# A change to a kernel

A Trainium2 kernel in Tile. Each change is traced through the code before it is run; then its result is given, and at the end why.

## The inputs

From the reference program:

~~~python
D_MODEL = 1024
BATCH = 1
SEQ = 1024
DEPTH = 1
MEM_LEN = 256
MIX_W = 512
N_BRANCH = 3
CONV_K = 3
SB_HEADS = 8
SB_HEAD_DIM = MIX_W // SB_HEADS
SB_BLOCK = 128
RWKV_HEADS = 8
RWKV_HEAD = MIX_W // RWKV_HEADS
DECAY_LORA = 64
ICLR_LORA = 64
GATE_LORA = 128
VRES_LORA = 32
DECAY_SCALE = math.exp(-0.5)
CA_HEADS = 4
CA_HEAD_DIM = D_MODEL // CA_HEADS
FFN_DIM = 2816
FFN_CONV_K = 3
RMS_EPS = 1e-6
GN_EPS = 64e-5
CONV_COLS = 3 * MIX_W
SB_COLS = 3 * MIX_W
GATE_COLS = N_BRANCH * D_MODEL
RWKV_COLS = 3 * MIX_W + DECAY_LORA + ICLR_LORA + GATE_LORA
COMB_COLS = CONV_COLS + SB_COLS + GATE_COLS + RWKV_COLS
OFF_SB = CONV_COLS
OFF_GATE = OFF_SB + SB_COLS
OFF_RWKV = OFF_GATE + GATE_COLS
kernel_name = "hybrid_gated_conv_stickbreak_rwkv7_block"
_drawn_inputs = setup_inputs
def setup_inputs(seed: int = 0) -> dict:
    key = jax.random.key(seed)
    ks = iter(jax.random.split(key, 48))
    def nrm(shape, scale):
        return jax.random.normal(next(ks), shape, jnp.float32) * scale
    def gain(shape):
        return 1.0 + nrm(shape, 0.02)
    L, Lv, D, W, F = DEPTH, DEPTH - 1, D_MODEL, MIX_W, FFN_DIM
    return {
        "x": nrm((BATCH, SEQ, D), 1.0),
        "mem": nrm((BATCH, MEM_LEN, D), 1.0),
        "norm_mix": gain((L, D)),
        "w_comb": nrm((L, D, COMB_COLS), D ** -0.5),
        "conv_w": nrm((L, CONV_K, W), 0.5),
        "mu_rwkv": jax.random.uniform(next(ks), (L, RWKV_COLS), jnp.float32),
        "w0": 0.5 + nrm((L, W), 0.5),
        "w_lora": nrm((L, DECAY_LORA, W), 0.1),
        "a0": nrm((L, W), 0.3),
        "a_lora": nrm((L, ICLR_LORA, W), 0.1),
        "g_lora": nrm((L, GATE_LORA, W), GATE_LORA ** -0.5),
        "k_k": 1.0 + nrm((L, W), 0.1),
        "k_a": 1.0 + nrm((L, W), 0.1),
        "r_k": nrm((L, RWKV_HEADS, RWKV_HEAD), 0.1),
        "lnx_w": gain((L, W)),
        "lnx_b": nrm((L, W), 0.02),
        "w_vres": nrm((Lv, D, VRES_LORA), D ** -0.5),
        "mu_vres": jax.random.uniform(next(ks), (Lv, VRES_LORA), jnp.float32),
        "v0": nrm((Lv, W), 0.3),
        "v_lora": nrm((Lv, VRES_LORA, W), 0.1),
        "branch_proj": nrm((L, N_BRANCH, W, D), W ** -0.5),
        "gate_b": nrm((L, N_BRANCH, D), 0.01),
        "w_mix_out": nrm((L, D, D), D ** -0.5),
        "norm_ca": gain((L, D)),
        "norm_mem": gain((L, D)),
        "ca_wq": nrm((L, D, D), D ** -0.5),
        "ca_wkv": nrm((L, D, 2 * D), D ** -0.5),
        "ca_wo": nrm((L, D, D), D ** -0.5),
        "norm_ffn": gain((L, D)),
        "ffn_up": nrm((L, D, 2 * F), D ** -0.5),
        "ffn_conv_w": nrm((L, FFN_CONV_K, 2 * F), 0.5),
        "ffn_conv_b": nrm((L, 2 * F), 0.02),
        "ffn_down": nrm((L, F, D), F ** -0.5),
        "norm_final": gain((D,)),
    }
def setup_inputs(seed=0):
    import zlib
    import numpy as np
    out = dict(_drawn_inputs(seed))
    spreads = {}
    factors = {'norm_mix': 2.794,
     'k_k': 8.0,
     'lnx_w': 8.0,
     'lnx_b': 8.0,
     'gate_b': 8.0,
     'norm_ca': 8.0,
     'norm_mem': 8.0,
     'norm_ffn': 5.396,
     'ffn_conv_b': 5.024,
     'norm_final': 2.842}
    for name, (base, spread) in spreads.items():
        noise = np.random.default_rng([zlib.crc32(name.encode()), seed]).standard_normal(out[name].shape)
        drawn = base * np.exp(spread * noise) if base else spread * noise
        out[name] = jnp.asarray(drawn.astype(out[name].dtype))
    for name, factor in factors.items():
        out[name] = (out[name] * factor).astype(out[name].dtype)
    return out
~~~

## The kernel

This version passes the check below. Parts that the changes do not touch are left out, as marked.

~~~python
import math
from contextlib import ExitStack
import concourse.bass as bass
import concourse.tile as tile
from concourse import mybir
from concourse.masks import make_identity
F32 = mybir.dt.float32
F32R = mybir.dt.float32r
AF = mybir.ActivationFunctionType
ALU = mybir.AluOpType
PSUM = bass.MemoryType.PSUM
DRAM = bass.MemoryType.DRAM
P = 128
D = 1024
T = 1024
KD = D // P
W = 512
MEM = 256
FF = 2816
NF = FF // P
NT = T // P
# ... lines 22 to 24 left out
OFF_SB = 3 * W
OFF_GATE = 6 * W
OFF_RWKV = OFF_GATE + 3 * D
SEG = 256
NSEG = T // SEG
CH = 64
CPS = SEG // CH
RIGHT = "right"
# ... lines 33 to 41 stand in the diff
POOL_T = ("t1", "t3", "t4")
AHEAD_TILES = 2
GROUPS = (2, 2, 3, 3, 3, 4, 4)
def hybrid_block(tc, A, out):
    nc = tc.nc
    v_, s_, g_, pe = nc.vector, nc.scalar, nc.gpsimd, nc.tensor
    dma = nc.sync.dma_start
    root = ExitStack()
    class Lined:
        def __init__(self, inner):
            self.inner = inner
        def tile(self, shape, dtype, **kw):
            if math.prod(shape[1:]) % LINE:
                kw["padded_shape"] = [shape[0], -(-shape[1] // LINE) * LINE]
            return self.inner.tile(shape, dtype, **kw)
    def pool(stack, name, bufs=1, space=None, side=None):
        kw = dict(name=name, bufs=bufs)
        if side is not None:
            kw["side"] = side
        if space is not None:
            kw["space"] = space
        if space is not DRAM:
            kw["reuse_waits"] = "tile"
        made = stack.enter_context(tc.tile_pool(**kw))
        return Lined(made) if space is None else made
    def f32(ap):
        return ap.bitcast(F32)
    with root:
        edge = root.enter_context(tc.tile_pool(name="edge", bufs=1, side=RIGHT))
        v_.memset(edge.tile([P, EDGE], F32, name="edge"), 0.0)
        const = pool(root, "const")
        pd = pool(root, "pd", 2, PSUM)
        pq = pool(root, "pq", 4, PSUM)
        dram = pool(root, "dram", 1, DRAM)
        def PD():
            return pd.tile([P, 1024], F32, name="pd")
        def PQ():
# ... lines 79 to 84 stand in the diff
        bon_d = dram.tile([P, 4, T], F32, name="bon_d")
        g_d = dram.tile([P, 4, T], F32, name="g_d")
        mk_d = dram.tile([P, 8, MEM], F32, name="mk_d")
        h_d = dram.tile([NT, P, D], F32, name="h_d")
        hid_d = dram.tile([NF, P, T], F32, name="hid_d")
        mv_d = dram.tile([P, 2, D], F32, name="mv_d")
        ident = const.tile([P, P], F32, name="ident")
        make_identity(nc, ident)
        mix = ExitStack()
        mcon = pool(mix, "mconst")
# ... lines 95 to 98 left out
        gm = mcon.tile([P, P], F32, name="gm")
        g_.memset(gm, 1.0)
        for r0 in (0, 64):
# ... lines 102 to 140 left out
        def col(name, j):
            return prm[:, OF[name] + j:OF[name] + j + 1]
# ... lines 143 to 163 left out
        def norm_T(pl, xts, gb, hi, lo, ahead=1, on_pool=()):
            ready = []
            for i in range(len(xts) + ahead):
# ... lines 167 to 182 left out
                for b in range(2):
                    ps = PQ()
                    for j in range(4):
                        pe.transpose(out=ps[:, j * P:(j + 1) * P],
                                     in_=xs[:, (4 * b + j) * P:(4 * b + j + 1) * P],
                                     identity=ident)
# ... lines 189 to 192 left out
        def split_tile(pl, src, shape, lo_e="dve", tag="w", parts=2, rbufs=3):
            lo = pl.tile(shape, F32R, name=tag + "l")
            hi = pl.tile(shape, F32R, name=tag + "h")
            n = shape[1] // parts
            for q in range(parts):
                sl = slice(q * n, (q + 1) * n)
                raw = pl.tile([P, n] + list(shape[2:]), F32, name=tag + "r", bufs=rbufs)
                with tc.high_priority(offset=400):
                    dma(raw, src[:, sl])
                with tc.high_priority(offset=100):
                    s_.copy(hi[:, sl], raw)
                    (v_ if lo_e == "dve" else g_).tensor_tensor(lo[:, sl], raw, f32(hi[:, sl]),
                                                                ALU.subtract)
            return hi, lo
        def dense_fm(ps, wh, wl, xh, xl, nk, kw, half_outer=False):
            def three(k, h):
                o = ps[:, h * 512:(h + 1) * 512]
                pe.matmul(o, wh(k), xh(k, h), start=k == 0, stop=False)
                pe.matmul(o, wh(k), xl(k, h), start=False, stop=False)
                pe.matmul(o, wl(k), xh(k, h), start=False, stop=k == nk - 1)
            if half_outer:
                for h in range(2):
                    for k in range(nk):
                        three(k, h)
            else:
                for k in range(nk):
                    for h in range(2):
                        o = ps[:, h * 512:(h + 1) * 512]
                        pe.matmul(o, wh(k), xh(k, h), start=k == 0, stop=False)
                        pe.matmul(o, wh(k), xl(k, h), start=False, stop=False)
# ... lines 223 to 228 stand in the diff
        xn_lo = xnp.tile([P, KD, T], F32R, name="xn_lo")
        w_comb = A["w_comb"][0].rearrange("(k p) c -> p k c", p=P)
        def proj(pl, c0, half_outer=False, **kw):
            wh, wl = split_tile(pl, w_comb[:, :, c0:c0 + P], [P, KD, P], **kw)
            ps = PD()
            dense_fm(ps, lambda k: wh[:, k, :], lambda k: wl[:, k, :],
                     lambda k, h: xn_hi[:, k, h * 512:(h + 1) * 512],
                     lambda k, h: xn_lo[:, k, h * 512:(h + 1) * 512], KD, None, half_outer)
            return ps
        wf = pool(mix, "wf", 2)
        mst = ExitStack()
        mnp = pool(mst, "memn", side=RIGHT)
        mT = mnp.tile([P, KD, MEM], F32R, name="mT_hi")
        mTl = mnp.tile([P, KD, MEM], F32R, name="mT_lo")
        with ExitStack() as st:
            sp = pool(st, "start")
            xts = [sp.tile([P, D], F32, name="xt", bufs=8) for _ in range(NT)]
# ... lines 246 to 261 left out
        with ExitStack() as st:
            wp = wf
            kp = pool(st, "kp", 1)
# ... lines 265 to 269 left out
            def stacked(r0, tag):
                hi = kp.tile([P, W], F32R, name=tag + "h")
# ... lines 272 to 283 left out
            bmr = kp.tile([P, P], F32R, name="bmr")
# ... lines 285 to 295 left out
            xl = shifted(12, 12, "r", half_outer=True)
# ... lines 297 to 299 left out
            for x, r0 in ((xw, 0), (xa, 64)):
                src = xl[r0:r0 + 64, :]
                s_.copy(x[r0:r0 + 64, :], src)
                v_.tensor_tensor(x[64 - r0:128 - r0, :], src, f32(x[r0:r0 + 64, :]), ALU.subtract)
            xg = shifted(13, 13, "r", half_outer=True)
            s_.activation(xg, xg, AF.Sigmoid)
            xgh = kp.tile([P, T], F32R, name="rkh")
            xgl = kp.tile([P, T], F32R, name="rkl")
            s_.copy(xgh, xg)
            v_.tensor_tensor(xgl, xg, f32(xgh), ALU.subtract)
            def small(use, *terms):
                for h in range(2):
                    tk = slice(h * 512, (h + 1) * 512)
                    ps = PQ()
                    for i, (w, x) in enumerate(terms):
                        pe.matmul(ps, w, x[:, tk], start=i == 0, stop=i == len(terms) - 1)
                    use(tk, ps)
            for p in range(4):
                cs_ = slice(p * P, (p + 1) * P)
                gt = kp.tile([P, T], F32, name="gt", bufs=2)
# ... lines 320 to 325 stand in the diff
                small(lambda t, ps: s_.activation(sg[:, t], ps, AF.Sigmoid, bias=col("w0", p)),
                      (ww[0][:, cs_], xw), (ww[1][:, cs_], xw))
                a = kp.tile([P, T], F32, name="a", bufs=2)
                small(lambda t, ps: s_.activation(a[:, t], ps, AF.Sigmoid, bias=col("a0", p)),
                      (wa[0][:, cs_], xa), (wa[1][:, cs_], xa))
                cs = kp.tile([P, T], F32, name="cs")
                v_.tensor_tensor_scan(cs, rm, sg, 0.0, ALU.mult, ALU.add)
                v_.tensor_tensor(sg, cs, sg, ALU.subtract)
                s_.activation(sg, sg, AF.Exp, scale=-DS)
                Pt = kp.tile([P, T], F32, name="Pt")
                s_.activation(Pt, cs, AF.Exp, scale=-DS)
                s_.activation(cs, cs, AF.Exp, scale=DS)
                v_.tensor_copy(PC[:, p, :], Pt.rearrange("p (c t) -> p c t", t=CH)[:, :, CH - 1])
                AR = kp.tile([P, 16, 2, CH], F32, name="AR")
                BK = kp.tile([P, 16, 2, CH], F32, name="BK")
# ... lines 341 to 346 stand in the diff
                for hf in range(2):
                    ps = PQ()
                    for q in range(4):
                        tt = 4 * hf + q
                        pe.transpose(out=ps[:, q * P:(q + 1) * P], in_=kkr[:, tt * P:(tt + 1) * P],
                                     identity=ident)
                    sq = kp.tile([P, 8, 64], F32, name="sq", bufs=2)
                    s_.activation(sq.rearrange("p a t -> p (a t)"), ps, AF.Square)
                    v_.reduce_sum(out=nv[:, 8 * hf:8 * hf + 8], in_=sq, axis=AX)
                nr = kp.tile([P, 16], F32, name="nr", bufs=2)
                s_.activation(nr, nv, AF.Sqrt)
                v_.tensor_scalar(nr, nr, 1e-30, None, ALU.max)
                ni = kp.tile([P, 16], F32, name="ni", bufs=2)
                v_.reciprocal(ni, nr)
                v_.tensor_tensor(ni, nv, ni, ALU.mult)
                v_.tensor_tensor(nr, nr, ni, ALU.add)
# ... lines 363 to 365 left out
                for hf in range(2):
                    ps = PQ()
                    for q in range(4):
                        tt = 4 * hf + q
                        pe.transpose(out=ps[:, q * P:(q + 1) * P],
                                     in_=bc[:, 2 * tt:2 * tt + 2, :].rearrange("p a b -> p (a b)"),
                                     identity=ident)
# ... lines 373 to 375 left out
                g_.tensor_tensor(kkr, kkr, a, ALU.mult)
                v_.scalar_tensor_tensor(BK[:, :, 0, :], c3(kkr), -1.0, c3(cs), ALU.mult, ALU.mult)
                v_.tensor_scalar(a, a, -1.0, col("k_a", p), ALU.add, ALU.mult)
                v_.scalar_tensor_tensor(k, a, 1.0, k, ALU.add, ALU.mult)
                g_.tensor_tensor(BK[:, :, 1, :], c3(k), c3(cs), ALU.mult)
# ... lines 381 to 383 left out
                g_.tensor_tensor(AR[:, :, 1, :], c3(r), c3(Pt), ALU.mult)
                dma(AR_d[:, :, p].rearrange("s p c x t -> p s (c x t)"),
                    AR.rearrange("p (s c) x t -> p s (c x t)", s=NSEG))
                rk = kp.tile([P, T], F32, name="bc")
                v_.scalar_tensor_tensor(rk, r, col("r_k", p), k, ALU.mult, ALU.mult)
                rkh = kp.tile([P, T], F32R, name="rkh")
                rkl = kp.tile([P, T], F32R, name="rkl")
                s_.copy(rkh, rk)
# ... lines 392 to 422 stand in the diff
            ps = PD()
            o = ps[:, 0:MEM]
            for k in range(KD):
                pe.matmul(o, wh[:, k, :], mT[:, k, :], start=k == 0, stop=False)
                pe.matmul(o, wh[:, k, :], mTl[:, k, :], start=False, stop=False)
                pe.matmul(o, wl[:, k, :], mT[:, k, :], start=False, stop=k == KD - 1)
            t = ftp.tile([P, T], F32, name="ft")
            s_.copy(t[:, 0:MEM], o)
            dma(mk_d[:, c, :], t[:, 0:MEM])
        def mem_v_tile(c):
            cs = slice(D + c * 256, D + (c + 1) * 256)
            w2 = [split_tile(wf, wkv[:, 4 * b:4 * b + 4, cs], [P, 4, 256], lo_e="pool")
                  for b in range(2)]
            ps = PD()
            for m in range(2):
                o = ps[:, m * 256:(m + 1) * 256]
                mc = slice(m * P, (m + 1) * P)
                for k in range(KD):
                    wh, wl = w2[k // 4]
                    pe.matmul(o, mT[:, k, mc], wh[:, k % 4, :], start=k == 0, stop=False)
                    pe.matmul(o, mT[:, k, mc], wl[:, k % 4, :], start=False, stop=False)
                    pe.matmul(o, mTl[:, k, mc], wh[:, k % 4, :], start=False, stop=k == KD - 1)
# ... lines 445 to 459 stand in the diff
            v_.memset(S, 0.0)
            def group_norm(yt, t0):
                tk = slice(t0, t0 + P)
                mn = rp.tile([P, 8], F32, name="mn", bufs=2)
                v_.reduce_sum(out=mn, in_=yt, axis=AX)
                v_.tensor_scalar(mn, mn, 1.0 / 64, None, ALU.mult)
                v_.tensor_tensor(yt, yt, mn[:, :, None].to_broadcast([P, 8, 64]), ALU.subtract)
# ... lines 467 to 470 left out
                v_.tensor_scalar(nv, nv, 1.0 / 64, GN_EPS, ALU.mult, ALU.add)
                nr = rsqrt(rp, nv, 8)
                v_.tensor_tensor(yt, yt, nr[:, :, None].to_broadcast([P, 8, 64]), ALU.mult)
                ps = PQ()
                for pr in range(4):
                    pe.transpose(out=ps[:, pr * P:(pr + 1) * P],
                                 in_=yt[:, 2 * pr:2 * pr + 2, :].rearrange("p a b -> p (a b)"),
                                 identity=ident)
                bon = rp.tile([P, 4, P], F32, name="bon")
                dma(bon, bon_d[:, :, tk])
                gt = rp.tile([P, 4, P], F32, name="gt")
                dma(gt, g_d[:, :, tk])
                z = rp.tile([P, 4, P], F32, name="z")
                for pr in range(4):
                    s_.activation(z[:, pr, :], ps[:, pr * P:(pr + 1) * P], AF.Identity,
                                  scale=col("lnx_w", pr), bias=col("lnx_b", pr))
# ... lines 487 to 489 left out
            def prepare(s):
# ... lines 491 to 498 left out
                for c in range(CPS):
                    for hf in range(2):
                        ps = PQ()
                        for q in range(4):
                            r0, pr = 64 * hf, q
# ... lines 504 to 572 left out
            def chunk(s, c, seg, v3, S, yt):
# ... lines 574 to 597 left out
                X = rp.tile([64, 8, 64], F32, name="X")
# ... lines 599 to 612 left out
                po = PQ()
# ... lines 614 to 619 left out
                r0 = 64 * (c % 2)
# ... lines 621 to 623 left out
            for _ in solve(0, seg, inv):
                pass
            combine(seg, *inv)
            for s in range(NSEG):
                v3 = values(s)
                nxt, inv = None, []
                steps = iter(())
                if s + 1 < NSEG:
                    nxt = prepare(s + 1)
                    steps = solve(s + 1, nxt, inv)
                for c in range(CPS):
                    if c % 2 == 0:
                        yt = rp.tile([P, 8, 64], F32, name="yt", bufs=2)
                    S = chunk(s, c, seg, v3, S, yt)
                    for _ in range(SOLVE_STEPS):
                        next(steps, None)
                    if c % 2 == 1:
                        group_norm(yt, s * SEG + (c - 1) * CH)
# ... lines 642 to 714 stand in the diff
                elif n == 640:
                    cuts = [(0, 384), (384, 640)]
                else:
                    cuts = [(0, 512), (512, n)]
                for c0, c1 in cuts:
                    ps = PQ()
                    o = ps[:, 0:c1 - c0]
                    pe.matmul(o, qh[:, i * P:(i + 1) * P], ks[:, c0:c1], start=True, stop=False)
                    pe.matmul(o, ql[:, i * P:(i + 1) * P], ks[:, c0:c1], start=False, stop=True)
                    e = min(c1, n)
                    s_.activation(Z[:, c0:e], ps[:, 0:e - c0], AF.Sigmoid)
                    s_.activation(B[:, c0:e], ps[:, 0:e - c0], AF.Sigmoid, scale=-1.0)
                if i % 2 == 0:
                    g_.memset(Z[:, n:n + P], 0.0)
                for t, fv in ((Z, 0.0), (B, 1.0)):
                    g_.affine_select(out=t[:, n - P:n], in_=t[:, n - P:n],
                                     compare_op=ALU.is_gt, fill=fv, base=0,
                                     pattern=[[-1, P]], channel_multiplier=1)
                v_.tensor_tensor_scan(B[:, 0:n][:, ::-1], B[:, 0:n][:, ::-1],
# ... lines 734 to 741 stand in the diff
                        for i2 in range(2):
                            pe.transpose(out=ps[:, j2 * 256 + i2 * P:j2 * 256 + i2 * P + P],
                                         in_=Zs[i2][:, j * P:(j + 1) * P], identity=ident)
                    ah = sp.tile([P, 512], F32R, name="ah", bufs=3)
# ... lines 746 to 751 stand in the diff
                        sl = slice(j2 * 256, j2 * 256 + 256)
# ... lines 753 to 758 stand in the diff
                v_.tensor_tensor(yo[a0:a0 + 64, m * 256:(m + 1) * 256],
                                 po[a0:a0 + 64, 0:256], tp[a0:a0 + 64], ALU.add)
# ... lines 761 to 770 stand in the diff
                        Zs = []
# ... lines 772 to 805 stand in the diff
            for i in order:
                ps = PD()
                tk = slice(i * P, (i + 1) * P)
                for k in range(n):
                    (ah, al), (wh, wl) = acts[k], ws[k]
                    for c in range(2):
                        cs = slice(c * 512, (c + 1) * 512)
                        pe.matmul(ps[:, cs], ah[:, tk], wh[:, cs], start=k == 0, stop=False)
                        pe.matmul(ps[:, cs], ah[:, tk], wl[:, cs], start=False, stop=False)
                    for c in range(2):
                        cs = slice(c * 512, (c + 1) * 512)
                        pe.matmul(ps[:, cs], al[:, tk], wh[:, cs], start=False, stop=k == n - 1)
                if add:
                    v_.tensor_tensor(h[i], ps, h[i], ALU.add)
                else:
                    with tc.high_priority(offset=600):
# ... lines 822 to 843 stand in the diff
                v_.tensor_tensor(ml, gt, f32(mh), ALU.subtract)
                return mh, ml
            acts = [merged(0), merged(1)]
            for j in range(0, KD, 2):
                if j + 2 < KD:
                    acts += [merged(j + 2), merged(j + 3)]
                accumulate(wp, acts[:2], [A["w_mix_out"][0, k * P:(k + 1) * P, :]
                                          for k in (j, j + 1)])
                acts = acts[2:]
        mrg.close()
        mix.close()
        with ExitStack() as st:
            wp = pool(st, "wc", 2)
            s3 = ExitStack()
            hnp = pool(s3, "hn", side=RIGHT)
            hh = hnp.tile([P, KD, T], F32R, name="hn_hi")
            hl = hnp.tile([P, KD, T], F32R, name="hn_lo")
# ... lines 861 to 870 left out
            def q_proj(hd):
                q = []
                for dt in range(2):
                    c = 2 * hd + dt
                    wh, wl = split_tile(wp, wq[:, :, c * P:(c + 1) * P], [P, KD, P], rbufs=1)
# ... lines 876 to 880 left out
                    qh = ap.tile([P, T], F32R, name="qh")
                    ql = ap.tile([P, T], F32R, name="ql")
# ... lines 883 to 886 left out
            def attend(hd, q):
# ... lines 888 to 905 left out
                def softmax(i2):
                    ps = PQ()
                    e = cp.tile([P, 512], F32, name="e", bufs=2)
                    for x in range(2):
                        tk = slice((2 * i2 + x) * P, (2 * i2 + x + 1) * P)
                        oo = ps[:, x * 256:(x + 1) * 256]
                        for dt in range(2):
                            qh, ql = q[dt]
# ... lines 914 to 920 left out
                    for x in range(2):
                        sl = slice(x * 256, (x + 1) * 256)
                        s_.activation(e[:, sl], ps[:, sl], AF.Exp, scale=1.0 / 16,
                                      bias=mx[:, x:x + 1], accum_out=sm[:, x:x + 1])
# ... lines 925 to 929 left out
                def turn(i2, e, pT):
                    ps = PQ()
                    for m in range(2):
                        for x in range(2):
                            pe.transpose(out=ps[:, m * 256 + x * P:m * 256 + (x + 1) * P],
                                         in_=e[:, x * 256 + m * P:x * 256 + (m + 1) * P],
                                         identity=ident)
                    p3 = ps.rearrange("p (m t) -> p m t", m=2)
                    sl = slice(i2 * 256, (i2 + 1) * 256)
                    s_.copy(pT[0][:, :, sl], p3)
                    v_.tensor_tensor(pT[1][:, :, sl], p3, f32(pT[0][:, :, sl]), ALU.subtract)
# ... lines 941 to 953 left out
                for i2 in range(4):
                    if i2 % 2 == 0:
                        pT = [cp.tile([P, 2, 512], F32R, name=f"pT{x}") for x in range(2)]
                    nxt = softmax(i2 + 1) if i2 < 3 else None
# ... lines 958 to 973 left out
            X = {n: [xc.tile([P, 4, 512], F32R, name=f"{n}{x}") for x in range(2)]
# ... lines 975 to 983 left out
            def put(n, src, q):
                hi, lo = (x[:, :, q * P:(q + 1) * P] for x in X[n])
# ... lines 986 to 989 left out
            def operands(i):
                with tc.high_priority(offset=100):
                    xs = normed(i)
                for b in range(2):
                    ps = PQ()
                    for j in range(4):
                        pe.transpose(out=ps[:, j * P:(j + 1) * P],
                                     in_=xs[:, (4 * b + j) * P:(4 * b + j + 1) * P],
                                     identity=ident)
# ... lines 999 to 1018 left out
            wpt = [wp.tile([P, 2, 4, P], F32R, name="wp", bufs=10)]
# ... lines 1020 to 1030 left out
                t = wpt.pop() if wpt else wp.tile([P, 2, 4, P], F32R, name="wp", bufs=10)
# ... lines 1032 to 1147 left out
~~~

## The check

Each version is built for the chip and then run in the instruction-level simulator with its race detector on. The run must end, and the outputs must be finite and agree with the reference within bounds. A version can fail by a data race, a semaphore race, a deadlock, NaN or inf, wrong values, a read of memory that it has not written, or a refusal by the build. The simulator fills memory that was never written with NaN and refuses most reads of bytes that still belong to an earlier tile. Tile gives a tile its slot at its first write; tiles of one tag take their slots in the order in which the code first writes them, while other ready work may be reordered; a deadlock over slots is found when the kernel is built. The race detector takes semaphore waits and drains, with what follows from them, as order. Queue order serves between TensorE's matmuls and transposes, except in the row-tile case below; on another engine it does not order a compute instruction's write after an earlier compute instruction's read, whatever the distance. It also counts as data races, when nothing orders them, two engines on one PSUM bank and 32-partition quadrant, reads included; two matmuls from different row tiles of one tiling mode into one bank and quadrant; and two Pool instructions in which different Q7 cores both read or both write the same 16 partitions, the cores being counted from each operand's start partition. A wait on an engine's compute instruction covers its earlier compute instructions. Most reads of SBUF or PSUM bytes last written under another tensor's name are refused, padding included.

## Change 1, to the kernel above

~~~diff
--- before.py
+++ after.py
@@ -33,9 +33,8 @@
 LINE = 64
 EDGE = 24
 AX = mybir.AxisListType.X
-FILL = "gm" * 12 + "g" * 12 + "cccc"
-FILL_R = 24
-FILL_S = 5
+FILL = "gm" * 12
+FILL_S = ("pcpgpcgg", "pcpgpcgg", "pgpgpgggg")
 SOLVE_STEPS = 11
 MERGE = (0, 2, 1)
 POOL_X = (4, 5, 6, 7)
@@ -79,6 +78,7 @@
             return pq.tile([P, 512], F32, name="pq")
         gate_d = dram.tile([3, KD, P, T], F32, name="gate_d")
         y_d = dram.tile([3, P, 4, T], F32, name="y_d")
+        acc_d = dram.tile([2, KD, P, T], F32, name="acc_d")
         AR_d = dram.tile([NSEG, P, 4, CPS, 2, CH], F32, name="AR_d")
         BK_d = dram.tile([NSEG, P, 4, CPS, 2, CH], F32, name="BK_d")
         v_d = dram.tile([P, 4, T], F32, name="v_d")
@@ -223,6 +223,22 @@
                     for h in range(2):
                         o = ps[:, h * 512:(h + 1) * 512]
                         pe.matmul(o, wl(k), xh(k, h), start=False, stop=k == nk - 1)
+        def run_all(steps):
+            while True:
+                try:
+                    next(steps)
+                except StopIteration as end:
+                    return end.value
+        def dense_steps(ps, wh, wl, xh, xl, nk):
+            for k in range(nk):
+                for h in range(2):
+                    o = ps[:, h * 512:(h + 1) * 512]
+                    pe.matmul(o, wh(k), xh(k, h), start=k == 0, stop=False)
+                    pe.matmul(o, wh(k), xl(k, h), start=False, stop=False)
+                for h in range(2):
+                    o = ps[:, h * 512:(h + 1) * 512]
+                    pe.matmul(o, wl(k), xh(k, h), start=False, stop=k == nk - 1)
+                yield k
         xst = ExitStack()
         xnp = pool(xst, "xn", side=RIGHT)
         xn_hi = xnp.tile([P, KD, T], F32R, name="xn_hi")
@@ -320,6 +336,7 @@
                 small(lambda t, ps: s_.copy(gt[:, t], ps),
                       (gwh[:, cs_], xgh), (gwh[:, cs_], xgl), (gwl[:, cs_], xgh))
                 dma(g_d[:, p, :], gt)
+            bonus = []
             for p in range(4):
                 cs_ = slice(p * P, (p + 1) * P)
                 sg = kp.tile([P, T], F32, name="sg")
@@ -341,6 +358,8 @@
                 def c3(t):
                     return t.rearrange("p (c t) -> p c t", t=CH)
                 k = shifted(4 + p, 4 + p, "k")
+                if bonus:
+                    bonus.pop()()
                 kkr = kp.tile([P, T], F32, name="kkr")
                 s_.activation(kkr, k, AF.Identity, scale=col("k_k", p))
                 nv = kp.tile([P, 16], F32, name="nv", bufs=2)
@@ -392,31 +411,80 @@
                 v_.tensor_tensor(rkl, rk, f32(rkh), ALU.subtract)
                 vv = shifted(8 + p, 8 + p, "v")
                 dma(v_d[:, p, :], vv)
-                bon = kp.tile([P, T], F32, name="gt", bufs=2)
-                small(lambda t, ps: v_.tensor_tensor(bon[:, t], ps, vv[:, t], ALU.mult),
-                      (bmr, rkh), (bmr, rkl))
-                dma(bon_d[:, p, :], bon)
+                def add_bonus(p=p, rkh=rkh, rkl=rkl, vv=vv):
+                    bon = kp.tile([P, T], F32, name="gt", bufs=2)
+                    small(lambda t, ps: v_.tensor_tensor(bon[:, t], ps, vv[:, t], ALU.mult),
+                          (bmr, rkh), (bmr, rkl))
+                    dma(bon_d[:, p, :], bon)
+                bonus.append(add_bonus)
+            bonus.pop()()
         ftp = pool(mix, "ft", 2)
-        def conv_tile(j):
-            ps = proj(wf, W + j * P, lo_e="pool")
-            u = ftp.tile([P, T], F32, name="ft")
-            s_.copy(u, ps)
-            ps = proj(wf, 2 * W + j * P, lo_e="pool")
-            v_.tensor_tensor(u, ps, u, ALU.mult)
-            t = ftp.tile([P, T], F32, name="ft")
-            s_.activation(t, u, AF.Identity, scale=col("conv_w", 8 + j))
-            v_.scalar_tensor_tensor(t[:, 1:T], u[:, 0:T - 1], col("conv_w", 4 + j), t[:, 1:T],
-                                    ALU.mult, ALU.add)
-            v_.scalar_tensor_tensor(t[:, 2:T], u[:, 0:T - 2], col("conv_w", j), t[:, 2:T],
-                                    ALU.mult, ALU.add)
-            ps = proj(wf, j * P, lo_e="pool")
-            v_.tensor_tensor(t, ps, t, ALU.mult)
-            dma(y_d[0][:, j, :], t)
+        def conv_jobs(j):
+            own = {}
+            def first(ps):
+                own["u"] = ftp.tile([P, T], F32, name="ft")
+                s_.copy(own["u"], ps)
+            def second(ps):
+                u = own["u"]
+                v_.tensor_tensor(u, ps, u, ALU.mult)
+                t = own["t"] = ftp.tile([P, T], F32, name="ft")
+                s_.activation(t, u, AF.Identity, scale=col("conv_w", 8 + j))
+                v_.scalar_tensor_tensor(t[:, 1:T], u[:, 0:T - 1], col("conv_w", 4 + j), t[:, 1:T],
+                                        ALU.mult, ALU.add)
+                v_.scalar_tensor_tensor(t[:, 2:T], u[:, 0:T - 2], col("conv_w", j), t[:, 2:T],
+                                        ALU.mult, ALU.add)
+            def third(ps):
+                v_.tensor_tensor(own["t"], ps, own["t"], ALU.mult)
+                dma(y_d[0][:, j, :], own["t"])
+            return [(W + j * P, first), (2 * W + j * P, second), (j * P, third)]
+        def gate_job(n, j):
+            def use(ps):
+                t = ftp.tile([P, T], F32, name="ft")
+                s_.activation(t, ps, AF.Sigmoid, bias=col("gate_b", n * KD + j))
+                dma(gate_d[n, j], t)
+            return OFF_GATE + n * D + j * P, use
         def gate_tile(n, j):
-            ps = proj(wf, OFF_GATE + n * D + j * P, lo_e="pool")
-            t = ftp.tile([P, T], F32, name="ft")
-            s_.activation(t, ps, AF.Sigmoid, bias=col("gate_b", n * KD + j))
-            dma(gate_d[n, j], t)
+            c0, use = gate_job(n, j)
+            use(proj(wf, c0, lo_e="pool"))
+        def proj_run(job):
+            c0, use = job
+            def load():
+                return split_tile(wf, w_comb[:, :, c0:c0 + P], [P, KD, P], lo_e="pool")
+            def run(w):
+                ps = PD()
+                yield from dense_steps(ps, lambda k: w[0][:, k, :], lambda k: w[1][:, k, :],
+                                       lambda k, h: xn_hi[:, k, h * 512:(h + 1) * 512],
+                                       lambda k, h: xn_lo[:, k, h * 512:(h + 1) * 512], KD)
+                use(ps)
+            return load, run, KD
+        class Stream:
+            def __init__(self, jobs, yields):
+                self.jobs = list(jobs)
+                self.rate = sum(n for _, _, n in jobs) / yields
+                self.due = 0.0
+                self.now = None
+                self.next = self.jobs[0][0]()
+            def step(self):
+                while True:
+                    if self.now is None:
+                        if not self.jobs:
+                            return False
+                        w = self.next
+                        run = self.jobs.pop(0)[1]
+                        if self.jobs:
+                            self.next = self.jobs[0][0]()
+                        self.now = run(w)
+                    if next(self.now, "end") != "end":
+                        return True
+                    self.now = None
+            def beside(self, work):
+                for _ in work:
+                    self.due += self.rate
+                    while self.due >= 1:
+                        self.due -= 1
+                        self.step()
+                while self.step():
+                    pass
         wkv = A["ca_wkv"][0].rearrange("(k p) c -> p k c", p=P)
         def mem_k_tile(c):
             wh, wl = split_tile(wf, wkv[:, :, c * P:(c + 1) * P], [P, KD, P], lo_e="pool")
@@ -445,15 +513,10 @@
             t = ftp.tile([P, T], F32, name="ft")
             s_.copy(t[:, 0:512], ps[:, 0:512])
             dma(mv_d[:, :, c * 256:(c + 1) * 256], t[:, 0:512].rearrange("p (m c) -> p m c", m=2))
-        gates = [(lambda n=n, j=j: gate_tile(n, j)) for n in range(3) for j in range(KD)]
+        gates = [(n, j) for n in range(3) for j in range(KD)]
+        convs = [job for j in range(4) for job in conv_jobs(j)]
         mems = ([(lambda c=c: mem_k_tile(c)) for c in range(8)]
                 + [(lambda c=c: mem_v_tile(c)) for c in range(4)])
-        convs = [(lambda j=j: conv_tile(j)) for j in range(4)]
-        fillers = {"g": gates, "m": mems, "c": convs}
-        fillers = [fillers[o].pop(0) for o in FILL]
-        def fill(n):
-            for _ in range(min(n, len(fillers))):
-                fillers.pop(0)()
         with ExitStack() as st:
             rp = pool(st, "rp", 1)
             S = rp.tile([P, 4, P], F32, name="S", bufs=2)
@@ -642,73 +705,80 @@
                 if nxt is not None:
                     combine(nxt, *inv)
                 seg = nxt
-        fill(FILL_R)
+        for o in FILL:
+            if o == "g":
+                gate_tile(*gates.pop(0))
+            else:
+                mems.pop(0)()
         mst.close()
         with ExitStack() as st:
-            wp = wf
             sp = pool(st, "sb", 1)
             s0 = ExitStack()
             sps = [pool(s0, "sb0", 1), sp]
-            bw = {}
-            def branch_y(yp, rpool, tag, n):
-                yh = yp.tile([P, 4, T], F32R, name="yh")
-                yl = yp.tile([P, 4, T], F32R, name="yl")
+            def branch_y(yh, yl, rpool, tag, n):
                 for k in range(4):
                     yr = rpool.tile([P, T], F32, name=tag)
                     dma(yr, y_d[n][:, k, :])
-                    s_.copy(yh[:, k, :], yr)
-                    v_.tensor_tensor(yl[:, k, :], yr, f32(yh[:, k, :]), ALU.subtract)
-                return yh, yl
-            def branch(n, j, y, wpool, rpool, tag):
-                if j % 2 == 0:
-                    bp = A["branch_proj"][0, n].rearrange("(k p) c -> p k c", p=P)
-                    bw[n] = split_tile(wpool, bp[:, :, j * P:(j + 2) * P], [P, 4, 2 * P])
-                wh, wl = bw[n]
+                    s_.copy(yh[k], yr)
+                    v_.tensor_tensor(yl[k], yr, f32(yh[k]), ALU.subtract)
+            def y_tiles(yp):
+                yh = yp.tile([P, 4, T], F32R, name="yh")
+                yl = yp.tile([P, 4, T], F32R, name="yl")
+                return [yh[:, k, :] for k in range(4)], [yl[:, k, :] for k in range(4)]
+            def branch_w(n, j, wpool):
+                bp = A["branch_proj"][0, n].rearrange("(k p) c -> p k c", p=P)
+                return split_tile(wpool, bp[:, :, j * P:(j + 2) * P], [P, 4, 2 * P])
+            def branch_steps(n, j, w, y, rpool, tag):
                 gt = rpool.tile([P, T], F32, name=tag)
                 dma(gt, gate_d[n, j])
                 ps = PD()
                 c0 = (j % 2) * P
-                dense_fm(ps, lambda k: wh[:, k, c0:c0 + P], lambda k: wl[:, k, c0:c0 + P],
-                         lambda k, f: y[0][:, k, f * 512:(f + 1) * 512],
-                         lambda k, f: y[1][:, k, f * 512:(f + 1) * 512], 4, None)
+                yield from dense_steps(ps, lambda k: w[0][:, k, c0:c0 + P],
+                                       lambda k: w[1][:, k, c0:c0 + P],
+                                       lambda k, f: y[0][k][:, f * 512:(f + 1) * 512],
+                                       lambda k, f: y[1][k][:, f * 512:(f + 1) * 512], 4)
                 return ps, gt
-            def sb_proj(p):
+            def sb_jobs(p, out):
                 pp = sps[p % 2]
-                ps = proj(wp, OFF_SB + 1024 + p * P)
-                vf = sp.tile([P, T], F32, name="vf")
-                s_.copy(vf, ps)
-                vt = pp.tile([P, 8, 2, 2, 64], F32R, name="vt")
-                for b in range(2):
-                    ps = PQ()
-                    for j in range(4):
-                        pe.transpose(out=ps[:, j * P:(j + 1) * P],
-                                     in_=vf[:, (4 * b + j) * P:(4 * b + j + 1) * P],
-                                     identity=ident)
-                    p4 = ps.rearrange("p (j h d) -> p j h d", j=4, h=2)
-                    hi = vt[:, 4 * b:4 * b + 4, :, 0, :]
-                    s_.copy(hi, p4)
-                    v_.tensor_tensor(vt[:, 4 * b:4 * b + 4, :, 1, :], p4, f32(hi), ALU.subtract)
-                ps = proj(wp, OFF_SB + 512 + p * P)
-                ks, qh, ql = [], [], []
-                for h in range(2):
-                    a0, b0 = 64 * h, 64 - 64 * h
-                    t = pp.tile([P, T], F32R, name="ks", bufs=2)
-                    s_.copy(t[a0:a0 + 64], ps[a0:a0 + 64])
-                    v_.tensor_tensor(t[b0:b0 + 64], ps[a0:a0 + 64], f32(t[a0:a0 + 64]),
-                                     ALU.subtract)
-                    ks.append(t)
-                ps = proj(wp, OFF_SB + p * P)
-                for h in range(2):
-                    a0, b0 = 64 * h, 64 - 64 * h
-                    t = pp.tile([P, T], F32R, name="qh", bufs=2)
-                    u = pp.tile([P, T], F32R, name="ql", bufs=2)
-                    for r0 in (0, 64):
-                        s_.activation(t[r0:r0 + 64], ps[a0:a0 + 64], AF.Copy, scale=0.125)
-                        v_.scalar_tensor_tensor(u[r0:r0 + 64], ps[a0:a0 + 64], 0.125,
-                                                f32(t[r0:r0 + 64]), ALU.mult, ALU.subtract)
-                    qh.append(t)
-                    ql.append(u)
-                return vt, ks, qh, ql
+                def use_v(ps):
+                    vf = sp.tile([P, T], F32, name="vf")
+                    s_.copy(vf, ps)
+                    vt = pp.tile([P, 8, 2, 2, 64], F32R, name="vt")
+                    for b in range(2):
+                        ps = PQ()
+                        for j in range(4):
+                            pe.transpose(out=ps[:, j * P:(j + 1) * P],
+                                         in_=vf[:, (4 * b + j) * P:(4 * b + j + 1) * P],
+                                         identity=ident)
+                        p4 = ps.rearrange("p (j h d) -> p j h d", j=4, h=2)
+                        hi = vt[:, 4 * b:4 * b + 4, :, 0, :]
+                        s_.copy(hi, p4)
+                        v_.tensor_tensor(vt[:, 4 * b:4 * b + 4, :, 1, :], p4, f32(hi),
+                                         ALU.subtract)
+                    out["vt"] = vt
+                def use_k(ps):
+                    out["ks"] = []
+                    for h in range(2):
+                        a0, b0 = 64 * h, 64 - 64 * h
+                        t = pp.tile([P, T], F32R, name="ks", bufs=2)
+                        s_.copy(t[a0:a0 + 64], ps[a0:a0 + 64])
+                        v_.tensor_tensor(t[b0:b0 + 64], ps[a0:a0 + 64], f32(t[a0:a0 + 64]),
+                                         ALU.subtract)
+                        out["ks"].append(t)
+                def use_q(ps):
+                    out["qh"], out["ql"] = [], []
+                    for h in range(2):
+                        a0 = 64 * h
+                        t = pp.tile([P, T], F32R, name="qh", bufs=2)
+                        u = pp.tile([P, T], F32R, name="ql", bufs=2)
+                        for r0 in (0, 64):
+                            s_.activation(t[r0:r0 + 64], ps[a0:a0 + 64], AF.Copy, scale=0.125)
+                            v_.scalar_tensor_tensor(u[r0:r0 + 64], ps[a0:a0 + 64], 0.125,
+                                                    f32(t[r0:r0 + 64]), ALU.mult, ALU.subtract)
+                        out["qh"].append(t)
+                        out["ql"].append(u)
+                return [(OFF_SB + 1024 + p * P, use_v), (OFF_SB + 512 + p * P, use_k),
+                        (OFF_SB + p * P, use_q)]
             def scores(i, n, Z, B, qh, ql, ks):
                 if n <= 512:
                     cuts = [(0, max(n, 256))]
@@ -734,8 +804,7 @@
                                       B[:, 0:1].to_broadcast([P, n]), 1.0, ALU.mult, ALU.bypass)
                 v_.tensor_tensor(Z[:, 0:n - 1], Z[:, 0:n - 1], B[:, 1:n], ALU.mult)
             def weighted(p, h, m, Zs, vt, yo):
-                po = PQ()
-                for jj in range(m + 1):
+                def turn(jj):
                     ps = PQ()
                     for j2 in range(2):
                         j = 2 * jj + j2
@@ -746,6 +815,13 @@
                     al = sp.tile([P, 512], F32R, name="al", bufs=3)
                     s_.copy(ah, ps)
                     v_.tensor_tensor(al, ps, f32(ah), ALU.subtract)
+                    return ah, al
+                cur = turn(0)
+                yield
+                po = PQ()
+                for jj in range(m + 1):
+                    nxt = turn(jj + 1) if jj < m else None
+                    ah, al = cur
                     for j2 in range(2):
                         j = 2 * jj + j2
                         lv = vt[:, j, h].rearrange("p x d -> p (x d)")
@@ -753,6 +829,9 @@
                         pe.matmul(po[:, 0:256], lv, ah[:, sl], start=j == 0, stop=False)
                         pe.matmul(po[:, 0:256], lv, al[:, sl], start=False,
                                   stop=j == 2 * m + 1)
+                    if nxt is not None:
+                        yield
+                    cur = nxt
                 a0, b0 = 64 * h, 64 - 64 * h
                 tp = sp.tile([P, 256], F32, name="tp", bufs=2)
                 s_.copy(tp[a0:a0 + 64], po[b0:b0 + 64, 0:256])
@@ -761,10 +840,7 @@
                 if h == 1 and m == 3:
                     dma(y_d[1][:, p, :], yo)
             late = []
-            def flush(keep=0):
-                while len(late) > keep:
-                    weighted(*late.pop(0))
-            def sb_att(p, vt, ks, qh, ql):
+            def sb_att(p, d):
                 yo = sp.tile([P, T], F32, name="yo", bufs=1)
                 for h in range(2):
                     for m in range(4):
@@ -772,34 +848,53 @@
                         for i in (2 * m, 2 * m + 1):
                             Z = sp.tile([P, T], F32, name="Z", bufs=4)
                             B = sp.tile([P, T], F32, name="B", bufs=2)
-                            scores(i, P * (i + 1), Z, B, qh[h], ql[h], ks[h])
+                            scores(i, P * (i + 1), Z, B, d["qh"][h], d["ql"][h], d["ks"][h])
                             Zs.append(Z)
-                        late.append((p, h, m, Zs, vt, yo))
-                        flush(1)
-            cur = sb_proj(0)
+                            yield
+                        if late:
+                            yield from weighted(*late.pop())
+                        late.append((p, h, m, Zs, d["vt"], yo))
+                if p == 3:
+                    yield from weighted(*late.pop())
+            YIELDS = 2 * 8 + 2 * 10
+            cur = {}
+            Stream([proj_run(job) for job in sb_jobs(0, cur)], 1).beside(())
             for p in range(3):
-                sb_att(p, *cur)
-                if p == 2:
-                    flush()
-                    s0.close()
-                cur = sb_proj(p + 1)
-                fill(FILL_S)
-            fill(len(fillers))
+                after = {}
+                ahead = sb_jobs(p + 1, after)
+                jobs = []
+                for o in FILL_S[p]:
+                    if o == "p":
+                        jobs.append(ahead.pop(0))
+                    elif o == "g":
+                        jobs.append(gate_job(*gates.pop(0)))
+                    else:
+                        jobs += [convs.pop(0) for _ in range(3)]
+                Stream([proj_run(job) for job in jobs], YIELDS).beside(sb_att(p, cur))
+                cur = after
             xst.close()
-            hp = pool(root, "h", side=RIGHT)
-            h = [hp.tile([P, D], F32, name=f"h{i}") for i in range(NT)]
-            for i in range(NT):
-                dma(h[i], A["x"][0, i * P:(i + 1) * P, :])
-            sb_att(3, *cur)
-            flush()
-            mrg = ExitStack()
-            accp = pool(mrg, "mac", side=RIGHT)
-            acc = [accp.tile([P, T], F32, name=f"acc{j}") for j in range(KD)]
-            yp = pool(mrg, "my", side=RIGHT)
-            y = branch_y(yp, ftp, "ft", MERGE[0])
-            for j in range(KD):
-                ps, gt = branch(MERGE[0], j, y, wf, ftp, "ft")
-                v_.tensor_tensor(acc[j], ps, gt, ALU.mult)
+            s0.close()
+            m0 = ExitStack()
+            y2 = y_tiles(pool(m0, "my2", side=RIGHT))
+            y0 = y_tiles(pool(m0, "my0", side=RIGHT))
+            mt = pool(m0, "mt", 6, side=RIGHT)
+            branch_y(*y0, mt, "mt", MERGE[0])
+            branch_y(*y2, mt, "mt", MERGE[1])
+            def merge_run(x, j):
+                n, y = MERGE[x], (y0, y2)[x]
+                def run(w):
+                    for jj in (j, j + 1):
+                        ps, gt = yield from branch_steps(n, jj, w, y, mt, "mt")
+                        v_.tensor_tensor(gt, ps, gt, ALU.mult)
+                        dma(acc_d[x, jj], gt)
+                return lambda: branch_w(n, j, wf), run, 8
+            Stream([merge_run(x, j) for x in range(2) for j in range(0, KD, 2)],
+                   YIELDS + 5).beside(sb_att(3, cur))
+            m0.close()
+        hp = pool(root, "h", side=RIGHT)
+        h = [hp.tile([P, D], F32, name=f"h{i}") for i in range(NT)]
+        for i in range(NT):
+            dma(h[i], A["x"][0, i * P:(i + 1) * P, :])
         def accumulate(wp, acts, wrows, after=None, rbufs=3, add=True, order=range(NT)):
             ws = [split_tile(wp, r, [P, D], rbufs=rbufs) for r in wrows] if wp else wrows
             n = len(acts)
@@ -822,22 +917,26 @@
                         s_.copy(h[i], ps)
                 if after is not None:
                     after(i)
-        mp = pool(mix, "mg", 4)
+        mp = pool(mix, "mg", 6)
+        mrg = ExitStack()
+        yp = pool(mrg, "my", side=RIGHT)
         wp = pool(mrg, "wm", 3, side=RIGHT)
-        with ExitStack() as st:
-            y = branch_y(pool(st, "my2"), mp, "gt", MERGE[1])
-            for j in range(KD):
-                ps, gt = branch(MERGE[1], j, y, wf, mp, "gt")
-                v_.tensor_tensor(gt, ps, gt, ALU.mult)
-                g_.tensor_tensor(acc[j], acc[j], gt, ALU.add)
         with ExitStack() as st:
             ap = pool(st, "ma", 4)
             n = MERGE[2]
-            y = branch_y(yp, mp, "gt", n)
+            y = y_tiles(yp)
+            branch_y(*y, mp, "gt", n)
+            bw = {}
             def merged(j):
-                ps, gt = branch(n, j, y, wp, mp, "gt")
+                if j % 2 == 0:
+                    bw[0] = branch_w(n, j, wp)
+                a0, a1 = (mp.tile([P, T], F32, name="gt") for _ in range(2))
+                dma(a0, acc_d[0, j])
+                dma(a1, acc_d[1, j])
+                g_.tensor_tensor(a0, a0, a1, ALU.add)
+                ps, gt = run_all(branch_steps(n, j, bw[0], y, mp, "gt"))
                 v_.tensor_tensor(gt, ps, gt, ALU.mult)
-                v_.tensor_tensor(gt, acc[j], gt, ALU.add)
+                v_.tensor_tensor(gt, a0, gt, ALU.add)
                 mh = ap.tile([P, T], F32R, name="mh")
                 ml = ap.tile([P, T], F32R, name="ml")
                 s_.copy(mh, gt)
~~~

### Trace

1. Hunks in order.
   - Constants: `FILL`, `FILL_S` change; `FILL_R` goes.
   - DRAM: new `acc_d` [2, 8, 128, 1024].
   - `run_all`, `dense_steps`: generator form of `dense_fm`, on a PD tile (two banks).
   - Bonus: deferred into the next `p`; tags `rkh`, `rkl`, `gt`, the `v` tile, PQ.
   - `conv_jobs`, `gate_job`, `proj_run`, `Stream`: tags `ft` (2), `wl`/`wh` (2), PD.
   - Fill lists: closures become jobs.
   - Stickbreak: `sb_jobs` returns jobs, `weighted` and `sb_att` become generators; tags `vt`, `ks`, `qh`, `ql`, `Z`, `yo`, PQ.
   - Merge: pools `my2`, `my0`, `mt` under `m0`; products go to `acc_d`; `h` is created later.
   - Final merge: `mp` of 6, `a0`/`a1` read back from `acc_d`.

2. Counts. `FILL` takes 12 gates and 12 mems (8+4). `FILL_S` has 3+3+6 = 12 g, 2+2 = 4 c and three p per string. The lists hold 24 gates, 12 conv jobs taken by threes, and three `sb_jobs` per head pair. All lists empty exactly.

3. `dense_steps`: for k=0 each half h issues `start=k == 0` as its first matmul. Halves are separate 2 KiB banks (512 fp32), so one start clears only its own half, as the Trainium skill's PSUM page states. The last `wl` matmul at k=7 (or 3) completes the sum. Values equal those of `dense_fm`.

4. Bonus. Is an operand overwritten before use? `bonus.pop()()` runs after `k = shifted(...)` of p+1, before the next `rkh`, `rkl` and `vv` writes. `p`, `rkh`, `rkl` and `vv` are bound by default arguments. The final pop covers p=3. `shifted` is left out; on the printed lines the old tiles are read before their tags are reused.

5. `Stream`. The constructor loads job 0; `step` loads job 1 before running job 0, so two `wl`/`wh` pairs are live against 2 slots. Job 2's load waits for job 0's matmuls, which depend on nothing later. `next(self.now, "end")` yields integers, and the ninth call performs `use(ps)`. One PD is live plus one being evacuated: 2 slots. Draining `while self.step()` completes every `use`, so `after` has all its keys before `cur = after`.

6. `ft` with conv: `u`, then `t`; `u` dies in `second`, `t` in `third`. Three conv jobs are consecutive, so no gate takes a slot between `u` and `t`. Two slots suffice.

7. `weighted`, m=3: PQ order is t0, t1, po, t2, t3, with `po` live throughout. `use_v` may add b0 and b1 between yields. Slots come from a free pool: po, b0, b1 and one turning tile make 4. `ah`/`al` have two live of 3. Four `Z` tiles are live (two late, two current), which matches `bufs=4`; the next score follows the end of the late work.

8. Carry across p. `late` keeps (p, 1, 3) into `sb_att(p+1)`. At p=1 the rate is 96/36 = 2.67, so after yield 4 ten steps are due and step 9 runs `use_v` of p=2. It writes `vt` in `sps[0]`, one slot, while `weighted(0,1,3)` still has jj=1..3 to issue reading the old `vt`. Does this deadlock? The release depends on all accessors, so `s_.copy(hi, p4)` waits for those matmuls. They need t2, t3, `ah` and `al`; b0 and b1 hold two PQ slots, po a third, and t2/t3 use the fourth in turn. Other ready work may be moved ahead, so the matmuls finish and `vt` is freed. No cycle. At p=2 (72/36 = 2.0) `use_v` lands after yield 5, with only t3 outstanding: the same result.

9. `yo` has one slot: `yo` of p+1 is first written after the carried `weighted` stores the old one by `dma(y_d[1][:, p, :], yo)`. Order of first writes agrees.

10. Closing `s0`. For p=2 `pp = sps[0]`, so its `vt` lives in `sb0`. `if p == 3: yield from weighted` does not flush at p=2, so the carried read of that `vt` is traced inside `sb_att(3)`, after `s0.close()`; the removed code had `flush()` before the close. Is `vt` overwritten?
    - Bytes: `wf` 22 KiB, `ft` 8, `sb` 78 (vf 4, vt 8, ks 8, qh 8, ql 8, ah 6, al 6, tp 2, yo 4, Z 16, B 8), `sb0` 32, `xn` 64: 204 KiB = 208896 of about 228000 bytes (the kernel sets `dynamic_dma_scratch_size=1024`), before constants. The gap between sides is thus at most 19 KiB, and about 15 KiB after constants.
    - After the closes the right side takes `my2` 32 + `my0` 32 + `mt` 24 = 88 KiB: 64 from `xn`, the gap, then 5 to 9 KiB from the top of `sb0`.
    - `sb0` is 32 KiB with `vt` its first tile, 8 KiB. If tags lie upward in order of creation, `mt` covers at most `ql` and part of `qh`; at least the lowest 8 KiB, `vt`, remains.
    - If the layout differs, `mt` tiles wait for the release of `vt`, provided that release counts later accessors. `weighted(2,1,3)` needs neither `mt` nor PD, so that wait ends.

    What remains is whether the builder accepts access after a pool's close. No printed line settles it, so this stays the main risk.

11. Merge. `branch_y` on y0 reads `y_d[0]`, whose conv writes were traced earlier, and on y2 reads `y_d[2]`, from the earlier RWKV phase. `y_d[1]` is read only after `sb_att(3)`. `merge_run` returns (lambda, run, 8) with its own n and j. `dma(acc_d[x, jj], gt)` for x=0,1 and jj=0..7 writes all 16 planes; `merged` reads `acc_d[0, j]` and `acc_d[1, j]` under the same name. The yields of the last pass are 4+16+20 = 40 against the divisor 41; the leftover drains.

12. Final merge. `g_.tensor_tensor(a0, a0, a1, ...)` is SBUF only, as the Trainium skill requires of GpSimd. `v_.tensor_tensor(gt, ps, gt, ...)` has one PSUM input. Each `merged` takes 3 of 6 `gt` slots. `h` is loaded before `accumulate` adds to it. `hp` opens on the right after `m0` and `xst` closed, with `mrg` above it, so stack order holds. Space: the last pass holds 22+8+78+88 = 196 KiB, below the earlier 204.

13. Weighing. Counts, PSUM, DRAM producers and slots close. The riskiest access is the p=2 `vt` read after `s0.close()`: the byte sum leaves it uncovered under upward layout, and a release that counts all accessors would order any overlap. The forecast is a narrow pass; a refused or stale read of that `vt` is the leading alternative.

Verdict before the run: it passes the check (chance of passing: 52 in 100).

### Result

The version passed the check. It also gave the right result on a Trainium2 chip.

## Why change 1 passed

A near version produced NaN or inf:

~~~text
NonfiniteError: gate_d_71 has 131072 nan elements, 100%
~~~

From that version to this one:

~~~diff
--- before.py
+++ after.py
@@ -35,5 +35,5 @@
 AX = mybir.AxisListType.X
 FILL = "gm" * 12
-FILL_S = ("pcpgpcgg", "pcpgpcgg", "pgpgpggg")
+FILL_S = ("pcpgpcgg", "pcpgpcgg", "pgpgpgggg")
 SOLVE_STEPS = 11
 MERGE = (0, 2, 1)
~~~

The place where this version could most easily break is the hand-counted work list. `gates` holds 3 × 8 = 24 pairs, `FILL` runs 12 of them, and the strings in `FILL_S` run 3 + 3 + 6 = 12. So `"pgpgpgggg"` takes the last pair, (2, 7), and every plane of `gate_d` is written before it is read.

The near version's third string, `"pgpgpggg"`, holds only five `g`, so 23 gates run. Nothing checks that `gates` is empty. The plane left out is `gate_d[2, 7]`. Its reader is `dma(gt, gate_d[n, j])` in `branch_steps`, reached from `merge_run` with `MERGE[1]` = 2 and j = 7.

The message counts 131072 NaN elements, 100%. That is 128 × 1024, exactly one plane of `gate_d`. It names no index, so (2, 7) comes from the pop order in the code. What the suffix in `gate_d_71` means is not printed.

The deciding rule comes from the check's description: memory never written holds NaN. That each plane needs its own writer comes from the code.

The read of `vt` after `s0.close()` was the other open risk. It passed in the simulator and on the chip.

The trace in hindsight. The forecast was right. Step 2 decided the case: its "3+3+6 = 12 g" with 12 from `FILL` makes 24, which is the count the near version misses by one. Recounts agree elsewhere: 96/36 = 2.67 puts `use_v` at yield 4 with jj=1..3 left, the last pass has 4 + 16 + 20 = 40 yields, and the pools sum to 204 KiB.

Step 10 rested on a guess about layout and about release after a pool's close. The pass settles that this build accepts the late `vt` read, though not by which of the two mechanisms. Step 4 leaned on the left-out `shifted`, and step 11 on a left-out write of `y_d[2]`. The ranking in step 13 put `vt` first, and no run shows a fault there.

To carry over. When a change spreads work over hand-written strings that pop jobs from lists, count the letters against each list's length, and match every DRAM plane that is read later with the job that writes it.
